# A change to a kernel

A Trainium2 kernel in Tile for eight cores. Each change is traced through the code before it is run; then its result is given, and at the end why.

## The inputs

From the reference program:

~~~python
D_MODEL = 2048
BATCH = 1
SEQ = 256
DEPTH = 1
GRID_W = 64
CTX_LEN = 256
N_HEADS_ATTN = 16
HEAD_DIM = 64
D_ATTN = N_HEADS_ATTN * HEAD_DIM
D_MIX = D_MODEL
D_CONV = D_MIX - D_ATTN
N_CONV_GROUPS = 16
CONV_WIDTH = 3
WIN_H = 8
WIN_W = 16
ROW_BLOCK = 2
D_FF = 5632
ROPE_BASE = 10000.0
EPS = 1e-6
N_MOD = 9
SPLITS = (D_ATTN, 2 * D_ATTN, 3 * D_ATTN, 3 * D_ATTN + D_CONV, 3 * D_ATTN + 2 * D_CONV)
D_IN = 3 * D_ATTN + 3 * D_CONV
kernel_name = "hybrid_na_shortconv_macaron_dit_layer"
_drawn_inputs = setup_float32
def setup_float32(seed: int = 0) -> dict:
    key = jax.random.key(0)
    ks = jax.random.split(key, 24)
    f32 = jnp.float32
    L, D = DEPTH, D_MODEL
    def nrm(k, shape, s):
        return jax.random.normal(k, shape, f32) * s
    def gain(k, shape):
        return 1.0 + 0.05 * jax.random.normal(k, shape, f32)
    return {
        "x": nrm(ks[0], (BATCH, SEQ, D), 1.0),
        "c": nrm(ks[1], (BATCH, D), 1.0),
        "ctx": nrm(ks[2], (BATCH, CTX_LEN, D), 1.0),
        "c_ctx": nrm(ks[3], (D,), 1.0),
        "w_ada": nrm(ks[4], (L, D, N_MOD * D), 0.5 * D ** -0.5),
        "b_ada": nrm(ks[5], (L, N_MOD * D), 0.02),
        "ff1_norm": gain(ks[6], (L, D)),
        "ff1_w_in": nrm(ks[7], (L, D, 2 * D_FF), D ** -0.5),
        "ff1_w_out": nrm(ks[8], (L, D_FF, D), D_FF ** -0.5),
        "mix_norm": gain(ks[9], (L, D)),
        "w_in": nrm(ks[10], (L, D, D_IN), D ** -0.5),
        "q_norm": gain(ks[11], (L, HEAD_DIM)),
        "k_norm": gain(ks[12], (L, HEAD_DIM)),
        "rpb": nrm(ks[13], (L, N_HEADS_ATTN, 2 * WIN_H - 1, 2 * WIN_W - 1), 0.1),
        "conv_w": nrm(ks[14], (L, CONV_WIDTH, D_CONV), CONV_WIDTH ** -0.5),
        "conv_b": nrm(ks[15], (L, D_CONV), 0.02),
        "out_norm_attn": gain(ks[16], (L, D_ATTN)),
        "out_norm_conv": gain(ks[17], (L, D_CONV)),
        "w_out": nrm(ks[18], (L, D_MIX, D), D_MIX ** -0.5),
        "ff2_norm": gain(ks[19], (L, D)),
        "ff2_w_in": nrm(ks[20], (L, D, 2 * D_FF), D ** -0.5),
        "ff2_w_out": nrm(ks[21], (L, D_FF, D), D_FF ** -0.5),
    }
def setup_float32(seed=0):
    import zlib
    import numpy as np
    out = dict(_drawn_inputs(seed))
    spreads = {}
    factors = {'ff1_norm': 7.116,
     'mix_norm': 2.911,
     'q_norm': 8.0,
     'k_norm': 8.0,
     'rpb': 40.716,
     'conv_b': 64.0,
     'out_norm_attn': 25.79,
     'out_norm_conv': 25.75,
     'ff2_norm': 8.0}
    for name, (base, spread) in spreads.items():
        noise = np.random.default_rng([zlib.crc32(name.encode()), seed]).standard_normal(out[name].shape)
        drawn = base * np.exp(spread * noise) if base else spread * noise
        out[name] = __import__('jax').numpy.asarray(drawn.astype(out[name].dtype))
    for name, factor in factors.items():
        out[name] = (out[name] * factor).astype(out[name].dtype)
    return out
def setup_inputs():
    return {k: jnp.asarray(v).astype(jnp.bfloat16) for k, v in setup_float32(0).items()}
~~~

## The kernel

This version passes the check below. Parts that the changes do not touch are left out, as marked.

~~~python
import numpy as np
import ml_dtypes
import concourse.bass as bass
import concourse.tile as tile
from concourse import mybir
BF = mybir.dt.bfloat16
F32 = mybir.dt.float32
F16 = mybir.dt.float16
HS = 2.0 ** -6
ALU = mybir.AluOpType
ACT = mybir.ActivationFunctionType
AX = mybir.AxisListType
GROUPS = [list(range(8))]
D = 2048
EPS = 1e-6
# ... lines 16 to 28 left out
def _tables():
# ... lines 30 to 33 left out
    cs = np.concatenate([np.cos(ar), np.cos(ar), np.cos(ac), np.cos(ac)], 1)
# ... lines 35 to 38 left out
    kc = np.arange(64)
# ... lines 40 to 49 left out
def kernel(tc, ins, outs):
# ... lines 51 to 64 left out
    ):
        def T(shape, dt=F32, name=None, tag=None, pool=ap, **kw):
            return pool.tile(shape, dt, name=name, tag=tag or name, **kw)
        nbank = [0]
        rot = list(range(8))
        def PS(shape, dt=F32):
            b = rot[nbank[0] % len(rot)]
            nbank[0] += 1
            return pp.tile(shape, dt, name=f"bank{b}", tag=f"bank{b}")
# ... lines 74 to 106 left out
        for cc in range(2):
            nc.sync.dma_start(out=par[12 + 9 * cc:21 + 9 * cc, :], in_=bav[:, bass.ds(pid * 2 + cc, 1), :].rearrange("j c q -> j (c q)"))
        load_ada(0)
        for nm, r0, n in rows:
            nc.gpsimd.dma_start(out=par[r0:r0 + n, :], in_=ins[nm][0].rearrange("(r q) -> r q", q=128))
        nc.gpsimd.dma_start(out=par[8:11, :], in_=ins["conv_w"][0])
        eyf = T([128, 128], F32, "eyf", pool=cp)
        nc.gpsimd.dma_start(out=eyf[:], in_=eyef[:, :])
        w1v = ins["ff1_w_in"][0].rearrange("(k p) (s c) -> p k s c", p=128, s=2)
        w2v = ins["ff2_w_in"][0].rearrange("(k p) (s c) -> p k s c", p=128, s=2)
        def load_ffin(v, nm, ks, ts, after=None):
            for k in ks:
                t = wp.tile([128, 2, 704], BF, name=f"{nm}{k}", tag=f"ffin{k}")
                bulk(t[:], v[:, k, :, bass.ds(pid * 704, 704)], after=after)
                after = None
                ts.append(t)
# ... lines 123 to 138 left out
        def rsqrt(dst, src, scale, bias, shape, nm):
            m = shape[1]
            x = T(shape, F32, f"rqx{nm}")
            y = T(shape, F32, f"rqy{nm}")
            t = T(shape, F32, f"rqt{nm}")
            nc.vector.tensor_scalar(x[:], src, 256.0 * scale, 256.0 * bias, ALU.mult, ALU.add)
            nc.vector.tensor_scalar(t[:].bitcast(I32), x[:].bitcast(I32), 1, None, ALU.logical_shift_right)
            nc.vector.tensor_scalar(y[:].bitcast(I32), t[:].bitcast(I32), -1, 0x5F3759DF, ALU.mult, ALU.add)
            for off in (-3.0, -12.0):
                o = dst if off == -12.0 else y[:]
                if m <= 2:
                    for c in range(m):
                        nc.vector.scalar_tensor_tensor(t[:, c:c + 1], y[:, c:c + 1], y[:, c:c + 1], x[:, c:c + 1], ALU.mult, ALU.mult)
                else:
                    nc.vector.tensor_tensor(t[:], y[:], y[:], ALU.mult)
                    nc.vector.tensor_tensor(t[:], t[:], x[:], ALU.mult)
                nc.vector.scalar_tensor_tensor(o, t[:], off, y[:], ALU.add, ALU.mult)
# ... lines 156 to 162 left out
        def norm_b(xT, i, t):
            t16 = t[:].bitcast(F16)
            for g in range(2):
# ... lines 166 to 169 left out
                (nc.vector.tensor_copy if g else nc.scalar.copy)(xT[:, g * 8:(g + 1) * 8, i * 128:(i + 1) * 128], ps[:])
        xnT = T([128, 16, 256], F16, "xnT")
        cnT = T([128, 16, 256], F16, "cnT")
# ... lines 173 to 175 left out
        pps = PS([128, 32], BF)
        nc.tensor.transpose(pps[:, :30], par[:30, :], ident[:30, :30])
        pt = T([128, 32], F32, "pt", pool=cp)
        nc.vector.tensor_copy(pt[:, :30], pps[:, :30])
        pb1 = T([128, 18], F32, "pb1", pool=cp)
        nc.vector.tensor_scalar(pb1[:], pt[:, 12:30], 1.0, None, ALU.add)
        def ada_mm(j):
            ps = PS([128, 2, 2], F32)
# ... lines 184 to 187 left out
        def bias2(j, b=None):
            src = (pt[:, 12:30] if b is None else b[:]).rearrange("p (c j) -> p j c", c=2)[:, j]
            return src.unsqueeze(2).to_broadcast([128, 2, 2])
        def ada_scale(j, grow, dst, mul=1.0):
            ps = ada_mm(j)
            t = T([128, 2, 2], F32, f"adat{j}")
            nc.vector.tensor_tensor(t[:], ps[:], bias2(j, pb1), ALU.add)
            g = pt[:, grow:grow + 2].unsqueeze(2).to_broadcast([128, 2, 2])
            if mul != 1.0:
                nc.vector.scalar_tensor_tensor(dst, t[:], float(mul), g, ALU.mult, ALU.mult)
            else:
                nc.vector.tensor_tensor(dst, t[:], g, ALU.mult)
        def ada_shift(j, dst):
            ps = ada_mm(j)
            nc.vector.tensor_tensor(dst, ps[:], bias2(j), ALU.add)
        def ada_gate(j, dst, mul):
            ps = ada_mm(j)
            nc.vector.tensor_tensor(dst, ps[:], bias2(j), ALU.add)
            if mul != 1.0:
                nc.vector.tensor_scalar(dst, dst, mul, None, ALU.mult)
        def ag(out, in_, pat, stream=None, extra=()):
            pairs = [(out, in_, pat)] + list(extra)
            with tc.collective(replica_groups=GROUPS, shared_outs=[o for o, _, _ in pairs], sems=1, stream=stream) as cc:
                (recv,) = cc.sems
                n = 0
                for o, i, p in pairs:
                    n += cc.remote_dma_broadcast_einops(o, i, remote_sem=recv, repeat=p, sizes={"a": 4, "p": 16} if "(a p)" in p else None)
                cc.wait_inc(recv, n, acquire=[o for o, _, _ in pairs])
        def ag2(out, in_, out2, in2, mid=None):
            with tc.collective(replica_groups=GROUPS, shared_outs=[out, out2], sems=2) as cc:
                r0, r1 = cc.sems
                n0 = cc.remote_dma_broadcast_einops(out, in_, remote_sem=r0, repeat="R p f -> S p R f")
                if mid:
                    mid()
                n1 = cc.remote_dma_broadcast_einops(out2, in2, remote_sem=r1, repeat="R p f -> S p R f")
                cc.wait_inc(r0, n0, acquire=[out])
                cc.wait_inc(r1, n1, acquire=[out2])
        def a2a(out, in_, stream=None):
            with tc.collective(replica_groups=GROUPS, shared_outs=[out], sems=1, stream=stream) as cc:
                (recv,) = cc.sems
                n = cc.remote_dma_broadcast_einops(out, in_, remote_sem=recv, rearrange="R p S f -> S p R f")
                cc.wait_inc(recv, n, acquire=[out])
# ... lines 230 to 237 left out
        qkg = T([128, 2], BF, "qkg", pool=cp)
        for j, nm in enumerate(("q_norm", "k_norm")):
            for hh in range(2):
                nc.gpsimd.dma_start(out=qkg[hh * 64:(hh + 1) * 64, j:j + 1], in_=ins[nm][0].rearrange("(p o) -> p o", o=1))
        bias = T([128, 2, 2, 256], BF, "bias", pool=cp)
        rp = ins["rpb"]
        for qt in range(2):
            for h in range(2):
                for a in range(2):
                    off = h * 465 + (7 - (2 * qt + 1 - a)) * 31 + 15 - 63
                    src = bass.AP(rp[:].tensor, off, [[1, 64], [31, 4], [1, 64]])
                    nc.gpsimd.dma_start(out=bias[a * 64:(a + 1) * 64, qt, h, :].rearrange("p (r c) -> p r c", r=4), in_=src)
        def modulate_k(dst, src, mods, k, v):
            g, b = mods[:, k // 2, k % 2, v:v + 1], mods[:, k // 2, k % 2, 2 + v:3 + v]
            if k % 2:
                return nc.scalar.activation(dst, src, ACT.Identity, bias=b, scale=g)
            return nc.vector.tensor_scalar(dst, src, g, b, ALU.mult, ALU.add)
# ... lines 255 to 258 left out
        hidx = T([128, 6, 256], F16, "hidx")
        hidc = T([128, 6, 256], F16, "hidc")
        nc.vector.memset(hidx[64:128, 5, :], 0.0)
        nc.vector.memset(hidc[64:128, 5, :], 0.0)
        def silu_to(src, n, nm, p=128):
            t = T([128, n], F32, nm, tag={"s5x": "s50", "s5c": "s51"}.get(nm, nm))
            nc.scalar.activation(t[:p], src, ACT.Silu)
            return t
        def swiglu(dst, s, lo, hi):
            nc.vector.scalar_tensor_tensor(dst[0:64], lo, HS, s[0:64], ALU.mult, ALU.mult)
            if hi is not None:
                nc.vector.scalar_tensor_tensor(dst[64:128], hi, HS, s[64:128], ALU.mult, ALU.mult)
        nbank[0] = 0
        banks = [PS([128, 512], F32) for _ in range(6)]
# ... lines 273 to 277 left out
        load_ffin(w1v, "w1_", range(4, 5), w1, after=m1_here)
        ct = [T([128, 2048], BF, f"ct{i}", tag=f"rcv{i}") for i in range(2)]
        bulk(ct[0][:], ins["ctx"][0, 0:128, :])
        load_ffin(w1v, "w1_", range(5, 8), w1)
        bulk(ct[1][:], ins["ctx"][0, 128:256, :])
        load_ffin(w1v, "w1_", range(8, 16), w1)
        xs = T([128, 2, 256], BF, "xs")
        csd = T([128, 2, 256], BF, "csd")
        nc.sync.dma_start(out=xs[:], in_=ins["x"][0].rearrange("(t p) c -> p t c", p=128)[:, :, bass.ds(pid * 256, 256)])
        nc.sync.dma_start(out=csd[:], in_=ins["ctx"][0].rearrange("(t p) c -> p t c", p=128)[:, :, bass.ds(pid * 256, 256)])
# ... lines 288 to 290 left out
        w1o = [wp.tile([128, 2, 2048], BF, name=f"w1o{i}", tag=f"wq{i}") for i in range(2)] + w1o
# ... lines 292 to 294 left out
        wo = wp.tile([128, 16, 256], BF, name="wo", tag="wo")
# ... lines 296 to 299 left out
        wmix = [wp.tile([128, 16, 2, 128], BF, name=f"wmix{i}", tag=f"wm{i}") for i in range(3)]
# ... lines 301 to 305 left out
        for k in range(16):
# ... lines 307 to 313 left out
            for i in range(5):
                nc.tensor.matmul(banks[i][:, 0:256], lhsT=lhs_in(w1, k, i), rhs=hx[:, k, :], start=(k == 0), stop=(k == 15), skip_group_check=True)
                nc.tensor.matmul(banks[i][:, 256:512], lhsT=lhs_in(w1, k, 5 + i), rhs=hx[:, k, :], start=False, stop=(k == 15), skip_group_check=True)
            nc.tensor.matmul(banks[5][:, 0:256], lhsT=lhs_in(w1, k, 10), rhs=hx[:, k, :], start=(k == 0), stop=(k == 15), skip_group_check=True)
# ... lines 318 to 327 left out
        class FFIn:
            def __init__(self, w, h, n, nm):
                self.w, self.h, self.n, self.nm = w, h, n, nm
                ps = PS([128, n], F32)
# ... lines 332 to 335 left out
            def pair(self, i, dst, dst5):
                n = self.n
                ps = PS([128, 2, n], F32)
# ... lines 339 to 342 left out
                swiglu(dst, s, self.prev, ps[0:64, 1, :])
# ... lines 344 to 347 left out
        for i in range(5):
            ffc.pair(i, hidc[:, i, :], hidc[:, 5, :])
        class FF2In:
            def __init__(self, w, h, n, nm):
                self.w, self.h, self.n, self.nm = w, h, n, nm
                ps = PS([128, n + 1], F32)
# ... lines 354 to 356 left out
            def begin(self, rb):
                n, self.rb, ps = self.n, rb, self.ps0
                bi = T([128, 1], F32, f"ffb5{self.nm}")
                nc.scalar.copy(bi[:], ps[:, n:n + 1])
                t = T([128, n], F32, f"fft5{self.nm}", tag="cgs")
                nc.vector.tensor_tensor(t[:], ps[:, 0:n], rb, ALU.mult)
                self.prev = (t[64:128], bi[64:128])
                self.s5 = T([128, n], F32, f"s5{self.nm}", tag=f"s5{self.nm[-1]}")
                nc.scalar.activation(self.s5[0:64], t[0:64], ACT.Silu, bias=bi[0:64], scale=1.0)
            def pair(self, i):
                n = self.n
                ps = PS([128, 2, n + 1], F32)
# ... lines 369 to 372 left out
            def finish(self, i, ps, dst, dst5):
                n = self.n
                bi = T([128, 2], F32, f"ffb{i % 3}")
                nc.scalar.copy(bi[:], ps[:, :, n])
                t = T([128, 2, n], F32, f"fft{i % 3}", tag=("ta0", "tb0", "tc0")[i % 3])
                nc.vector.tensor_tensor(t[:], ps[:, :, 0:n], self.rb.unsqueeze(1).to_broadcast([128, 2, n]), ALU.mult)
                s = T([128, n], F32, f"sil{i % 3}h", tag=f"sil{i % 2}")
                nc.scalar.activation(s[:], t[:, 0, :], ACT.Silu, bias=bi[:, 0:1], scale=1.0)
                nc.vector.scalar_tensor_tensor(dst[0:64], self.prev[0], self.prev[1], s[0:64], ALU.add, ALU.mult)
                nc.vector.scalar_tensor_tensor(dst[64:128], t[0:64, 1, :], bi[0:64, 1:2], s[64:128], ALU.add, ALU.mult)
                self.prev = (t[64:128, 1, :], bi[64:128, 1:2])
                if i == 4:
                    nc.vector.scalar_tensor_tensor(dst5[0:64], self.prev[0], self.prev[1], self.s5[0:64], ALU.add, ALU.mult)
        def shard_T(src, nm):
            o = T([128, 2, 256], F32, nm)
            ps = PS([128, 2, 256], BF)
            for h in range(2):
                for t in range(2):
                    nc.tensor.transpose(ps[:, h, t * 128:(t + 1) * 128], src[:, t, h * 128:(h + 1) * 128], ident)
            nc.vector.tensor_copy(o[:], ps[:])
            return o
        xTs = shard_T(xs, "xTs")
        cTs = shard_T(csd, "cTs")
        def ff1_out_part(hid, half, snd, Ss):
            for S in Ss:
                d = S * 2 + half
                ps = PS([128, 256], F32)
                for k in range(6):
                    nc.tensor.matmul(ps[:], lhsT=w1o[k // 2][:, k % 2, d * 128:(d + 1) * 128], rhs=hid[:, k, :], start=(k == 0), stop=(k == 5))
                (nc.vector.tensor_copy if S % 2 else nc.scalar.copy)(snd[:, S, :], ps[:])
        def resid(dst, rcv, base, gate):
            nc.vector.tensor_tensor(rcv[:, 0:4, :], rcv[:, 0:4, :], rcv[:, 4:8, :], ALU.add)
            nc.vector.tensor_tensor(rcv[:, 0:2, :], rcv[:, 0:2, :], rcv[:, 2:4, :], ALU.add)
            nc.vector.tensor_tensor(rcv[:, 0, :], rcv[:, 0, :], rcv[:, 1, :], ALU.add)
            nc.vector.scalar_tensor_tensor(dst, rcv[:, 0, :], gate, base, ALU.mult, ALU.add)
        def stats_col(dst, srcs, n):
            m = n // 128
            ps = PS([128, m], F32)
            for t in range(m):
                for i, q in enumerate(srcs):
                    nc.tensor.matmul(ps[:, t:t + 1], lhsT=q[:, t * 128:(t + 1) * 128], rhs=ones[:, 0:1], start=(i == 0), stop=(i == len(srcs) - 1))
            nc.vector.tensor_copy(dst, ps[:])
        def rstd_cols(r8, m, nm):
            r = T([128, m], F32, f"rc{nm}")
            nc.vector.tensor_reduce(r[:], r8.rearrange("p r m -> p m r"), AX.X, ALU.add)
            rsqrt(r[:], r[:], HS * HS / D, HS * HS * EPS, [128, m], f"c{nm}")
            return r
        def bcast_cols(dst, r, m, nm):
            ps = PS([128, m, 128], F32)
            for j in range(m):
                dg = T([128, 128], F32, f"dg{j}")
                nc.vector.tensor_scalar(dg[:], eyf[:], r[:, j:j + 1], None, ALU.mult)
                nc.tensor.matmul(ps[:, j, :], lhsT=onesf[:], rhs=dg[:], start=True, stop=True)
            nc.scalar.copy(dst, ps[:])
        FT = {"x": "xnT", "c": "cnT", "f0": "tok0", "f1": "tok1"}
        class Share:
# ... lines 429 to 435 stand in the diff
            def shift(self, sh):
                nc.vector.tensor_copy(self.xb[:, :, self.n:self.n + 2], sh.unsqueeze(2).to_broadcast([128, 2, 2]))
            def half(self, h, x1, gm):
                nc.vector.tensor_scalar(self.xb[:, h, 0:self.n], x1, gm, None, ALU.mult)
                nc.scalar.activation(self.sq[:, h, :], x1, ACT.Square)
            def bufs(self):
                self.r8 = T([128, 8, self.m], F32, f"r8{self.nm}")
                self.col = T([128, self.m], F32, f"col{self.nm}")
            def stats(self):
                stats_col(self.col[:], [self.sq[:, 0, :], self.sq[:, 1, :]], self.n)
            def ap(self, h=None):
                if h is None:
                    return self.full[:].rearrange("p r h f -> p r (h f)"), self.xb[:].rearrange("p h f -> p (h f)")
                return self.full[:, :, h, :], self.xb[:, h, :]
            def rstd(self):
                return rstd_cols(self.r8[:], self.m, self.nm)
        gate1 = T([128, 2, 2], F32, "gate1")
        g2 = T([128, 2, 2], F32, "g2")
        s2 = T([128, 2, 2], F32, "s2")
        ada_gate(2, gate1[:], 0.5 / HS)
        ada_scale(4, 2, g2[:], HS)
        ada_shift(3, s2[:])
        for qt in range(2):
            nc.vector.tensor_tensor(bias[:, qt], bias[:, qt], mask.unsqueeze(1).to_broadcast([128, 2, 256]), ALU.add)
        GA = "R p f -> S p R f"
        A2 = "R p S f -> S p R f"
        x1 = xTs
        x1c = cTs
        shx = Share(256, "x")
        shx.shift(s2[:, :, 0])
        shc = Share(256, "c")
        shc.shift(s2[:, :, 1])
        rx = [T([128, 8, 256], F16, f"rcvx{h}", tag=f"rcv{h}") for h in range(2)]
        rc = [T([128, 8, 256], F16, f"rcvc{h}", tag=f"tok{h}") for h in range(2)]
        cx = tc.collective(replica_groups=GROUPS, sems=9,
                           shared_outs=[t[:] for t in rx + rc] + [shx.full[:], shx.r8[:], shc.full[:], shc.r8[:]])
        cc = cx.__enter__()
        sm = cc.sems
        LO, HI = range(4), range(4, 8)
        def send(hid, half, rcv, sem, mid=None):
            snd = T([128, 8, 256], F16, f"snd{half}")
            ff1_out_part(hid, half, snd, LO)
            if mid:
                mid()
            ff1_out_part(hid, half, snd, HI)
            return cc.remote_dma_broadcast_einops(rcv[half][:], snd[:], remote_sem=sem, rearrange=A2)
        n = send(hidx, 0, rx, sm[0])
        cc.wait_inc(sm[0], n, acquire=[rx[0][:]])
        n = send(hidx, 1, rx, sm[1])
        resid(x1[:, 0, :], rx[0], xTs[:, 0, :], gate1[:, 0, 0:1])
        shx.half(0, x1[:, 0, :], g2[:, 0, 0:1])
        cc.wait_inc(sm[1], n, acquire=[rx[1][:]])
        def x_res():
            resid(x1[:, 1, :], rx[1], xTs[:, 1, :], gate1[:, 1, 0:1])
            shx.half(1, x1[:, 1, :], g2[:, 1, 0:1])
            o, i = shx.ap()
# ... lines 492 to 521 stand in the diff
            ps = PS([128, 257], F32) if ps is None else ps
            for k in ks:
                nc.tensor.matmul(ps[:], lhsT=wmix[s // 2][:, k, s % 2, :], rhs=h[:, k, 0:257], start=(k == 0), stop=(k == 15))
            return ps
        def scaled(ps, rb, nm, tag):
            b = T([128, 1], F32, f"b{nm}")
            nc.scalar.copy(b[:], ps[:, 256:257])
            t = T([128, 256], F32, f"t{nm}", tag=tag)
            nc.vector.tensor_tensor(t[:], ps[:, 0:256], rb, ALU.mult)
            return t, b
        def head_a(ps, rb, j, nm, tag, dt):
            t, b = scaled(ps, rb, nm, tag)
            sq = T([128, 256], BF, f"hsq{nm}")
            nc.scalar.activation(sq[:], t[:], ACT.Square, bias=b[:], scale=1.0)
            g = T([128, 256], dt, f"hg{nm}")
            nc.vector.tensor_scalar(g[:], t[:], b[:], qg[:, j:j + 1], ALU.add, ALU.mult)
            return g, sq
        def head_ss(sq):
            ps = PS([128, 256], F32)
            nc.tensor.matmul(ps[:], lhsT=blk, rhs=sq[:], start=True, stop=True)
# ... lines 542 to 548 stand in the diff
            nc.tensor.matmul(ps[:], lhsT=perm16[:], rhs=g[:], start=True, stop=True)
            return ps
        def head_rot(g, pr, r, dst, ta, tb):
            t1 = T([128, 256], F32, "rot1", tag=ta)
# ... lines 553 to 559 stand in the diff
            t, b = scaled(ps, rb, nm, tag)
            vb = T([128, 256], BF, f"vb{nm}")
            nc.scalar.activation(vb[:], t[:], ACT.Identity, bias=b[:], scale=1.0)
            def fin():
                pv = PS([128, 2, 128], BF)
                for tt in range(2):
                    nc.tensor.transpose(pv[:, tt, :], vb[:, tt * 128:(tt + 1) * 128], ident)
                nc.scalar.copy(vv[:, t0:t0 + 2, :], pv[:])
            return fin
        qp = proj(0, hmx)
        bcast_cols(rbx[:].rearrange("p (a b) -> p a b", a=2), rcx, 2, "rx")
        kp = proj(1, hmx)
        gq, sqq = head_a(qp, rbx[:], 0, "q", "ta0", F16)
        resid(x1c[:, 1, :], rc[1], cTs[:, 1, :], gate1[:, 1, 1:2])
# ... lines 574 to 599 stand in the diff
        load_ada(8)
# ... lines 601 to 626 stand in the diff
        gate3 = T([128, 2, 2], F32, "gate3")
        g2s = T([128, 2, 2], F32, "g2s")
        UNITS = [(qt, h) for qt in range(2) for h in range(2)]
# ... lines 630 to 649 stand in the diff
            nc.vector.reciprocal(sums[:, i:i + 1], sums[:, i:i + 1])
            dgs[u] = T([128, 128], F16, f"sdg{i}")
            nc.vector.tensor_scalar(dgs[u][:], ident16[:], sums[:, i:i + 1], None, ALU.mult)
        def soft_c(u):
            qt, h = u
# ... lines 655 to 661 stand in the diff
            po = [PS([128, 128], F32) for _ in range(2)]
            for h in range(2):
                for kt in range(4):
# ... lines 665 to 673 stand in the diff
        c8 = T([128, 8, 2], F32, "c8")
        ccol = T([128, 2], F32, "ccol")
        cvs = T([128, 256], BF, "cvs")
# ... lines 677 to 719 stand in the diff
        nc.vector.tensor_scalar(g2s[:], gate2[:], SQC, None, ALU.mult)
        shf = [Share(128, f"f{t}") for t in range(2)]
# ... lines 722 to 730 stand in the diff
                for r in range(8):
# ... lines 732 to 750 stand in the diff
        ns = []
        for t in range(2):
# ... lines 753 to 800 stand in the diff
            lo2.append(lf)
            pst = PS([128, 256], F32)
# ... lines 803 to 808 stand in the diff
            seq += [(hid2[t][1][:, r, a, :], w2o[(3 + a) // 2][:, (3 + a) % 2, r, :]) for a in range(2) for r in range(8)]
            seq += [(lo2[t][:, a, :], w2l[:, a, :]) for a in range(4)]
            for i, (l, r) in enumerate(seq):
                nc.tensor.matmul(ps[:], lhsT=l, rhs=r, start=(i == 0), stop=(i == len(seq) - 1))
            ot = T([128, 256], F32, f"ot{t}", tag=f"ta{t}")
            nc.vector.tensor_tensor(ot[:], ps[:], gtok[:], ALU.mult)
            ob = T([128, 256], BF, f"ob{t}")
            nc.vector.tensor_tensor(ob[:], ot[:], x2tok[:, t, :], ALU.add)
            of = T([128, 8, 256], BF, f"of{t}", tag=f"rcv{t}")
            ag(of[:], ob[:], "R p f -> S p R f")
            nc.sync.dma_start(out=outs[0][0, t * 128:(t + 1) * 128, :], in_=of[:].rearrange("p r f -> p (r f)"))
~~~

## The check

Each version is built for the chip and then run in the instruction-level simulator with its race detector on. The run must end, and the outputs must be finite and agree with the reference within bounds. A version can fail by a data race, a semaphore race, a deadlock, NaN or inf, wrong values, a read of memory that it has not written, or a refusal by the build. The simulator fills memory that was never written with NaN and refuses most reads of bytes that still belong to an earlier tile. Tile gives a tile its slot at its first write; tiles of one tag take their slots in the order in which the code first writes them, while other ready work may be reordered; a deadlock over slots is found when the kernel is built. The race detector takes semaphore waits and drains, with what follows from them, as order. Queue order serves between TensorE's matmuls and transposes, except in the row-tile case below; on another engine it does not order a compute instruction's write after an earlier compute instruction's read, whatever the distance. It also counts as data races, when nothing orders them, two engines on one PSUM bank and 32-partition quadrant, reads included; two matmuls from different row tiles of one tiling mode into one bank and quadrant; and two Pool instructions in which different Q7 cores both read or both write the same 16 partitions, the cores being counted from each operand's start partition. A wait on an engine's compute instruction covers its earlier compute instructions. Most reads of SBUF or PSUM bytes last written under another tensor's name are refused, padding included.

## Change 1, to the kernel above

~~~diff
--- before.py
+++ after.py
@@ -429,7 +429,7 @@
             def __init__(self, n, nm):
                 self.n, self.nm, self.m = n, nm, n // 128
                 self.xb = T([128, 2, n + 2], F16, f"xb{nm}")
-                self.sq = T([128, 2, n], BF, f"sq{nm}", tag="sq")
+                self.sq = T([128, 2, n], BF, f"sq{nm}", tag="hsqq" if nm == "f1" else "sq")
                 self.full = T([128, 8, 2, n + 2], F16, f"full{nm}", tag=FT[nm])
                 self.h = self.full[:].rearrange("p r h f -> p (r h) f")
                 self.bufs()
@@ -492,30 +492,43 @@
             return cc.remote_dma_broadcast_einops(o, i, remote_sem=sm[2], repeat=GA)
         nx = []
         nc0 = send(hidc, 0, rc, sm[4], lambda: nx.append(x_res()))
-        def x_stats():
-            shx.stats()
-            nx.append(cc.remote_dma_broadcast_einops(shx.r8[:], shx.col[:], remote_sem=sm[3], repeat=GA))
-            cc.wait_inc(sm[2], nx[0], acquire=[shx.full[:]])
-            cc.wait_inc(sm[3], nx[1], acquire=[shx.r8[:]])
-            cc.wait_inc(sm[4], nc0, acquire=[rc[0][:]])
-        nc1 = send(hidc, 1, rc, sm[5], x_stats)
         w2 = []
-        load_ffin(w2v, "w2_", range(6), w2)
         hmx = shx.h
+        snd = T([128, 8, 256], F16, "snd1")
+        ff1_out_part(hidc, 1, snd, range(3))
+        shx.stats()
+        nx.append(cc.remote_dma_broadcast_einops(shx.r8[:], shx.col[:], remote_sem=sm[3], repeat=GA))
+        cc.wait_inc(sm[2], nx[0], acquire=[shx.full[:]])
+        cc.wait_inc(sm[4], nc0, acquire=[rc[0][:]])
         resid(x1c[:, 0, :], rc[0], cTs[:, 0, :], gate1[:, 0, 1:2])
         shc.half(0, x1c[:, 0, :], g2[:, 0, 1:2])
         o, i = shc.ap(0)
         nh0 = cc.remote_dma_broadcast_einops(o, i, remote_sem=sm[6], repeat=GA)
+        ff1_out_part(hidc, 1, snd, range(3, 8))
+        nc1 = cc.remote_dma_broadcast_einops(rc[1][:], snd[:], remote_sem=sm[5], rearrange=A2)
+        cc.wait_inc(sm[3], nx[1], acquire=[shx.r8[:]])
         cc.wait_inc(sm[5], nc1, acquire=[rc[1][:]])
-        rcx = shx.rstd()
+        load_ffin(w2v, "w2_", range(6), w2)
+        qg = T([128, 2], F32, "qg")
+        nc.vector.tensor_copy(qg[:, 0:1], qkg[:, 0:1])
+        nc.vector.tensor_scalar(qg[:, 1:2], qkg[:, 1:2], 8.0, None, ALU.mult)
+        zp = T([128, 258], F32, "zp", tag="zp")
+        nc.vector.memset(zp[:], 0.0)
+        eps = {}
+        for nm, v in (("d", HS * HS * EPS), ("h", 64 * EPS), ("o", 1024 * EPS)):
+            eps[nm] = T([128, 1], F32, f"eps{nm}")
+            nc.vector.memset(eps[nm][:], v)
+        def ars(dst, src, scale, nm):
+            nc.scalar.activation(dst, src, ACT.Abs_reciprocal_sqrt, bias=eps[nm][:], scale=scale)
+        def core_sum(r8, m, nm):
+            r = T([128, m], F32, f"cs{nm}")
+            nc.vector.tensor_reduce(r[:], r8.rearrange("p r m -> p m r"), AX.X, ALU.add)
+            return r
+        rcx = core_sum(shx.r8[:], 2, "x")
+        ars(rcx[:], rcx[:], HS * HS / D, "d")
         qT = T([128, 256], F16, "qT")
         kT = T([128, 512], F16, "kT")
         vv = T([128, 4, 128], BF, "vv")
-        qg = T([128, 2], F32, "qg")
-        nc.vector.tensor_copy(qg[:, 0:1], qkg[:, 0:1])
-        nc.vector.tensor_scalar(qg[:, 1:2], qkg[:, 1:2], 8.0, None, ALU.mult)
-        scd = T([128, 1], F32, "scd")
-        nc.vector.memset(scd[:], 64 * EPS)
         rbx = T([128, 256], F32, "rbx")
         def proj(s, h, ks=range(16), ps=None):
             ks = list(ks)
@@ -542,7 +555,7 @@
             return ps
         def head_sqrt(ps, nm, tag):
             r = T([128, 256], F32, f"hr{nm}", tag=tag)
-            nc.scalar.activation(r[:], ps[:], ACT.Sqrt, bias=scd[:], scale=1.0)
+            ars(r[:], ps[:], 1.0, "h")
             return r
         def head_rot_mm(g):
             ps = PS([128, 256], F32)
@@ -553,7 +566,6 @@
             t2 = T([128, 256], F32, "rot2", tag=tb)
             nc.vector.tensor_tensor(t1[:], g[:], rope[:, 0, :], ALU.mult)
             nc.vector.tensor_tensor(t2[:], pr[:], rope[:, 1, :], ALU.mult)
-            nc.vector.reciprocal(r[:], r[:])
             nc.vector.tensor_tensor(t1[:], t1[:], t2[:], ALU.add)
             nc.vector.tensor_tensor(dst, t1[:], r[:], ALU.mult)
         def v_T(ps, rb, nm, tag, t0):
@@ -574,26 +586,26 @@
         shc.half(1, x1c[:, 1, :], g2[:, 1, 1:2])
         o, i = shc.ap(1)
         nh1 = cc.remote_dma_broadcast_einops(o, i, remote_sem=sm[7], repeat=GA)
-        vp = proj(2, hmx)
         prq = head_rot_mm(gq)
         rq = head_sqrt(head_ss(sqq), "q", "tc0")
+        vp = proj(2, hmx)
         gk, sqk = head_a(kp, rbx[:], 1, "k", "ta1", F16)
-        head_rot(gq, prq, rq, qT[:], "tb0", "cgs")
         shc.stats()
         n2 = cc.remote_dma_broadcast_einops(shc.r8[:], shc.col[:], remote_sem=sm[8], repeat=GA)
         cc.wait_inc(sm[6], nh0, acquire=[shc.full[:]])
         cc.wait_inc(sm[7], nh1, acquire=[shc.full[:]])
         cc.wait_inc(sm[8], n2, acquire=[shc.r8[:]])
         cx.__exit__(None, None, None)
+        head_rot(gq, prq, rq, qT[:], "tb0", "cgs")
         conv1 = proj(4, hmx)
         prk = head_rot_mm(gk)
         rk = head_sqrt(head_ss(sqk), "k", "tc1")
         vx_fin = v_T(vp, rbx[:], "vx", "ta0", 0)
         head_rot(gk, prk, rk, kT[:, 0:256], "tb1", "cgs")
         conv2 = proj(5, hmx)
-        conv0 = proj(3, hmx)
         hmc = shc.h
-        rcc = shc.rstd()
+        rcc = core_sum(shc.r8[:], 2, "c")
+        ars(rcc[:], rcc[:], HS * HS / D, "d")
         load_ada(7)
         load_ada(6)
         load_ffin(w2v, "w2_", range(6, 16), w2)
@@ -601,26 +613,20 @@
         w2o = [wp.tile([128, 2, 8, 256], BF, name=f"w2o{i}", tag=f"wq{i}") for i in range(3)]
         w2l = wp.tile([128, 4, 256], BF, name="w2l", tag="w2l")
         w2ov = ins["ff2_w_out"][0].rearrange("(r f) c -> f r c", r=8)
-        c1t, c1b = scaled(conv1, rbx[:], "c1", "tb0")
-        c2t, c2b = scaled(conv2, rbx[:], "c2", "tc0")
-        zp = T([128, 258], F32, "zp", tag="xs")
-        nc.vector.memset(zp[:], 0.0)
-        nc.scalar.activation(c1t[:], c1t[:], ACT.Identity, bias=c1b[:], scale=1.0)
-        nc.vector.scalar_tensor_tensor(zp[:, 1:257], c2t[:], c2b[:], c1t[:], ALU.add, ALU.mult)
         kcp = proj(1, hmc, range(0, 16, 2))
         proj(1, hmc, range(1, 16, 2), kcp)
         vx_fin()
         rbc = T([128, 256], F32, "rbc")
         bcast_cols(rbc[:].rearrange("p (a b) -> p a b", a=2), rcc, 2, "rc")
         vcp = proj(2, hmc)
+        c1t, c1b = scaled(conv1, rbx[:], "c1", "tb0")
+        nc.scalar.activation(c1t[:], c1t[:], ACT.Identity, bias=c1b[:], scale=1.0)
+        c2t, c2b = scaled(conv2, rbx[:], "c2", "tc0")
         gc, sqc_ = head_a(kcp, rbc[:], 1, "kc", "ta1", F32)
-        ssc = head_ss(sqc_)
-        rkc = head_sqrt(ssc, "kc", "tc1")
-        c0t, c0b = scaled(conv0, rbx[:], "c0", "csd")
-        nc.vector.reciprocal(rkc[:], rkc[:])
+        rkc = head_sqrt(head_ss(sqc_), "kc", "tc1")
         nc.vector.tensor_tensor(kT[:, 256:512], gc[:], rkc[:], ALU.mult)
         vc_fin = v_T(vcp, rbc[:], "vc", "ta0", 2)
-        vc_fin()
+        nc.vector.scalar_tensor_tensor(zp[:, 1:257], c2t[:], c2b[:], c1t[:], ALU.add, ALU.mult)
         g3 = T([128, 2, 2], F32, "g3")
         s3 = T([128, 2, 2], F32, "s3")
         gate2 = T([128, 2, 2], F32, "gate2")
@@ -630,20 +636,30 @@
         scb = {u: PS([128, 512], F32) for u in UNITS}
         for u in UNITS:
             nc.tensor.matmul(scb[u][:, 0:256], lhsT=anti, rhs=bias[:, u[0], u[1], :], start=True, stop=False, skip_group_check=True)
-        for u in UNITS:
+        def qk(u, lo):
             qt, h = u
             hp = slice(h * 64, (h + 1) * 64)
-            nc.tensor.matmul(scb[u][:, 0:256], lhsT=qT[hp, qt * 128:(qt + 1) * 128], rhs=kT[hp, 0:256], start=False, stop=True, skip_group_check=True)
-            nc.tensor.matmul(scb[u][:, 256:512], lhsT=qT[hp, qt * 128:(qt + 1) * 128], rhs=kT[hp, 256:512], start=False, stop=True, skip_group_check=True)
+            ks = slice(lo * 256, (lo + 1) * 256)
+            nc.tensor.matmul(scb[u][:, ks], lhsT=qT[hp, qt * 128:(qt + 1) * 128], rhs=kT[hp, ks], start=False, stop=True, skip_group_check=True)
+        mx = T([128, 2, 4], F32, "mx")
+        nm = T([128, 4], F32, "nm")
+        for u in UNITS:
+            qk(u, 0)
+        for i, u in enumerate(UNITS):
+            qk(u, 1)
+        conv0 = proj(3, hmx)
+        vc_fin()
+        for i, u in enumerate(UNITS):
+            nc.vector.tensor_reduce(mx[:, 0, i:i + 1], scb[u][:, 0:256], AX.X, ALU.max, negate=True)
         prt = [T([128, 2, 512], F16, f"pr{qt}", tag=("hidx", "hidc")[qt]) for qt in range(2)]
         sums = T([128, 4], F32, "sums")
         dgs = {}
         def soft_a(u):
             qt, h = u
             i = qt * 2 + h
-            nm = T([128, 1], F32, f"nm{i}")
-            nc.vector.tensor_reduce(nm[:], scb[u][:], AX.X, ALU.max, negate=True)
-            nc.scalar.activation(prt[qt][:, h, :], scb[u][:], ACT.Exp, bias=nm[:], accum_out=sums[:, i:i + 1])
+            nc.vector.tensor_reduce(mx[:, 1, i:i + 1], scb[u][:, 256:512], AX.X, ALU.max, negate=True)
+            nc.vector.tensor_tensor(nm[:, i:i + 1], mx[:, 0, i:i + 1], mx[:, 1, i:i + 1], ALU.min)
+            nc.scalar.activation(prt[qt][:, h, :], scb[u][:], ACT.Exp, bias=nm[:, i:i + 1], accum_out=sums[:, i:i + 1])
         def soft_b(u):
             qt, h = u
             i = qt * 2 + h
@@ -655,7 +671,7 @@
             ps = PS([128, 4, 128], F32)
             for kt in range(4):
                 nc.tensor.matmul(ps[:, kt, :], lhsT=prt[qt][:, h, kt * 128:(kt + 1) * 128], rhs=dgs[u][:], start=True, stop=True)
-            pT = T([128, 4, 128], F16, f"pT{qt}{h}", tag=f"t{'ab'[qt]}{h}")
+            pT = T([128, 4, 128], F16, f"pT{qt}{h}", tag={(0, 0): "tb1", (1, 0): "rbc"}.get(u))
             (nc.vector.tensor_copy if h else nc.scalar.copy)(pT[:], ps[:])
             return pT
         def pv(qt, pts):
@@ -665,9 +681,10 @@
                     nc.tensor.matmul(po[h][:], lhsT=vv[:, kt, :], rhs=pts[h][:, kt, :], start=(kt == 0), stop=(kt == 3))
             asn = T([128, 128], BF, f"asn{qt}")
             asq = T([128, 128], BF, f"asq{qt}")
+            nc.scalar.activation(asn[0:64], po[0][0:64], ACT.Identity, scale=pt[0:64, 6:7])
+            nc.vector.tensor_scalar(asn[64:128], po[1][64:128], pt[64:128, 6:7], None, ALU.mult)
             for h in range(2):
                 hp = slice(h * 64, (h + 1) * 64)
-                nc.vector.tensor_scalar(asn[hp], po[h][hp], pt[hp, 6:7], None, ALU.mult)
                 nc.scalar.activation(asq[hp], po[h][hp], ACT.Square)
             return asn, asq
         cvf = T([128, 8, 256], BF, "cvf", tag="snd0")
@@ -677,43 +694,47 @@
         af = [T([128, 8, 128], BF, f"af{qt}", tag=f"rcv{qt}") for qt in range(2)]
         a8 = [T([128, 8, 1], F32, f"a8{qt}") for qt in range(2)]
         acol = [T([128, 1], F32, f"acol{qt}") for qt in range(2)]
-        cx = tc.collective(replica_groups=GROUPS, shared_outs=[cvf[:], c8[:]] + [t[:] for t in af + a8], sems=4)
+        cx = tc.collective(replica_groups=GROUPS, shared_outs=[cvf[:], c8[:]] + [t[:] for t in af + a8], sems=6)
         cc = cx.__enter__()
         sm = cc.sems
+        yc = T([128, 256], F32, "yc")
         soft_a((0, 0))
         soft_a((0, 1))
         soft_b((0, 0))
+        soft_a((1, 0))
+        soft_b((0, 1))
+        soft_a((1, 1))
         ada_gate(5, gate2[:], 1.0)
-        soft_b((0, 1))
-        soft_a((1, 0))
-        soft_a((1, 1))
+        c0t, c0b = scaled(conv0, rbx[:], "c0", "csd")
         p00, p01 = soft_c((0, 0)), soft_c((0, 1))
         soft_b((1, 0))
         soft_b((1, 1))
+        nc.vector.tensor_scalar(yc[:], zp[:, 0:256], pt[:, 8:9], pt[:, 11:12], ALU.mult, ALU.add)
+        nc.vector.scalar_tensor_tensor(yc[:], zp[:, 1:257], pt[:, 9:10], yc[:], ALU.mult, ALU.add)
         asn, asq = pv(0, (p00, p01))
         n0 = cc.remote_dma_broadcast_einops(af[0][:], asn[:], remote_sem=sm[0], repeat=GA)
+        p10, p11 = soft_c((1, 0)), soft_c((1, 1))
         stats_col(acol[0][:], [asq[:]], 128)
-        n0 += cc.remote_dma_broadcast_einops(a8[0][:], acol[0][:], remote_sem=sm[0], repeat=GA)
-        p10, p11 = soft_c((1, 0)), soft_c((1, 1))
+        n0b = cc.remote_dma_broadcast_einops(a8[0][:], acol[0][:], remote_sem=sm[3], repeat=GA)
+        nc.vector.scalar_tensor_tensor(yc[:], zp[:, 2:258], pt[:, 10:11], yc[:], ALU.mult, ALU.add)
+        nc.vector.scalar_tensor_tensor(yc[:], c0t[:], c0b[:], yc[:], ALU.add, ALU.mult)
         asn, asq = pv(1, (p10, p11))
         n1 = cc.remote_dma_broadcast_einops(af[1][:], asn[:], remote_sem=sm[1], repeat=GA)
-        stats_col(acol[1][:], [asq[:]], 128)
-        n1 += cc.remote_dma_broadcast_einops(a8[1][:], acol[1][:], remote_sem=sm[1], repeat=GA)
-        yc = T([128, 256], F32, "yc")
-        nc.vector.tensor_scalar(yc[:], zp[:, 0:256], pt[:, 8:9], pt[:, 11:12], ALU.mult, ALU.add)
-        nc.vector.scalar_tensor_tensor(yc[:], zp[:, 1:257], pt[:, 9:10], yc[:], ALU.mult, ALU.add)
-        nc.vector.scalar_tensor_tensor(yc[:], zp[:, 2:258], pt[:, 10:11], yc[:], ALU.mult, ALU.add)
-        nc.vector.scalar_tensor_tensor(yc[:], c0t[:], c0b[:], yc[:], ALU.add, ALU.mult)
         nc.vector.tensor_scalar(cvs[:], yc[:], pt[:, 7:8], None, ALU.mult)
         csq = T([128, 256], BF, "csq")
         nc.scalar.activation(csq[:], yc[:], ACT.Square)
         n2 = cc.remote_dma_broadcast_einops(cvf[:], cvs[:], remote_sem=sm[2], repeat=GA)
         ada_scale(7, 4, g3[:], HS)
+        stats_col(acol[1][:], [asq[:]], 128)
+        n1b = cc.remote_dma_broadcast_einops(a8[1][:], acol[1][:], remote_sem=sm[4], repeat=GA)
         stats_col(ccol[:], [csq[:]], 256)
-        n2 += cc.remote_dma_broadcast_einops(c8[:], ccol[:], remote_sem=sm[2], repeat=GA)
-        cc.wait_inc(sm[0], n0, acquire=[af[0][:], a8[0][:]])
-        cc.wait_inc(sm[1], n1, acquire=[af[1][:], a8[1][:]])
-        cc.wait_inc(sm[2], n2, acquire=[cvf[:], c8[:]])
+        n2b = cc.remote_dma_broadcast_einops(c8[:], ccol[:], remote_sem=sm[5], repeat=GA)
+        cc.wait_inc(sm[0], n0, acquire=[af[0][:]])
+        cc.wait_inc(sm[3], n0b, acquire=[a8[0][:]])
+        cc.wait_inc(sm[1], n1, acquire=[af[1][:]])
+        cc.wait_inc(sm[2], n2, acquire=[cvf[:]])
+        cc.wait_inc(sm[4], n1b, acquire=[a8[1][:]])
+        cc.wait_inc(sm[5], n2b, acquire=[c8[:]])
         cx.__exit__(None, None, None)
         ada_shift(6, s3[:])
         SQC = float(np.sqrt(1024.0))
@@ -722,9 +743,8 @@
         for t in range(2):
             shf[t].shift(s3[:, :, 0])
         def norm_rows(dst, r8, m, nm):
-            r = T([128, m], F32, f"nr{nm}")
-            nc.vector.tensor_reduce(r[:], r8.rearrange("p r m -> p m r"), AX.X, ALU.add)
-            rsqrt(r[:], r[:], 1.0, 1024 * EPS, [128, m], f"w{nm}")
+            r = core_sum(r8, m, nm)
+            ars(r[:], r[:], 1.0, "o")
             bcast_cols(dst, r, m, nm)
         def w_out_mm(ps, s, src, tok):
             for h in range(2):
@@ -732,19 +752,20 @@
                     nc.tensor.matmul(ps[:, h, :], lhsT=wo[:, s * 8 + r, h * 128:(h + 1) * 128], rhs=src[:, r, tok], start=(r == 0), stop=(r == 7))
         rra = [T([128, 1, 128], F32, f"rra{t}", tag=f"ta{t}") for t in range(2)]
         pa = [PS([128, 2, 128], F32) for t in range(2)]
+        pc = PS([128, 2, 256], F32)
+        rrc = T([128, 2, 128], F32, "rrc", tag="cgs")
+        xc = T([128, 2, 256], F32, "xc", tag="cTs")
+        x2s = []
         w_out_mm(pa[0], 0, af[0], slice(0, 128))
         norm_rows(rra[0][:], a8[0][:], 1, "a0")
+        w_out_mm(pc, 1, cvf, slice(0, 256))
+        norm_rows(rrc[:], c8[:], 2, "cv")
+        for h in range(2):
+            nc.vector.scalar_tensor_tensor(xc[:, h, :], pc[:, h, :], g2s[:, h, 0:1], rrc[:].rearrange("p a b -> p (a b)"), ALU.mult, ALU.mult)
+        for h in range(2):
+            nc.vector.tensor_tensor(x1[:, h, :], x1[:, h, :], xc[:, h, :], ALU.add)
         w_out_mm(pa[1], 0, af[1], slice(0, 128))
         norm_rows(rra[1][:], a8[1][:], 1, "a1")
-        pc = PS([128, 2, 256], F32)
-        w_out_mm(pc, 1, cvf, slice(0, 256))
-        rrc = T([128, 2, 128], F32, "rrc", tag="cgs")
-        norm_rows(rrc[:], c8[:], 2, "cv")
-        xc = T([128, 2, 256], F32, "xc", tag="cTs")
-        x2s = []
-        for h in range(2):
-            nc.vector.scalar_tensor_tensor(xc[:, h, :], pc[:, h, :], g2s[:, h, 0:1], rrc[:].rearrange("p a b -> p (a b)"), ALU.mult, ALU.mult)
-            nc.vector.tensor_tensor(x1[:, h, :], x1[:, h, :], xc[:, h, :], ALU.add)
         cx = tc.collective(replica_groups=GROUPS, shared_outs=[t[:] for f in shf for t in (f.full, f.r8)], sems=4)
         cc = cx.__enter__()
         sm = cc.sems
@@ -753,48 +774,60 @@
             tok = slice(t * 128, (t + 1) * 128)
             for h in range(2):
                 nc.vector.scalar_tensor_tensor(xc[:, h, tok], pa[t][:, h, :], g2s[:, h, 0:1], rra[t][:, 0, :], ALU.mult, ALU.mult)
+            for h in range(2):
                 nc.vector.tensor_tensor(x1[:, h, tok], x1[:, h, tok], xc[:, h, tok], ALU.add)
+            for h in range(2):
                 shf[t].half(h, x1[:, h, tok], g3[:, h, 0:1])
             x2s.append(x1[:, :, tok])
             o, i = shf[t].ap()
             ns.append(cc.remote_dma_broadcast_einops(o, i, remote_sem=sm[2 * t], repeat=GA))
+        ada_gate(8, gate3[:], 0.5)
+        for t in range(2):
             shf[t].stats()
             ns.append(cc.remote_dma_broadcast_einops(shf[t].r8[:], shf[t].col[:], remote_sem=sm[2 * t + 1], repeat=GA))
         for t in range(2):
-            cc.wait_inc(sm[2 * t], ns[2 * t], acquire=[shf[t].full[:]])
-            cc.wait_inc(sm[2 * t + 1], ns[2 * t + 1], acquire=[shf[t].r8[:]])
+            cc.wait_inc(sm[2 * t], ns[t], acquire=[shf[t].full[:]])
+        for t in range(2):
+            cc.wait_inc(sm[2 * t + 1], ns[2 + t], acquire=[shf[t].r8[:]])
         cx.__exit__(None, None, None)
-        ada_gate(8, gate3[:], 0.5)
+        warm = T([128, 1], F32, "warm")
+        nc.scalar.activation(warm[:], g3[:, 0, 0:1], ACT.Silu)
         for k in range(5):
             bulk(w2o[k // 2][:, k % 2], w2ov[k * 128:(k + 1) * 128, :, bass.ds(pid * 256, 256)])
         for r in range(8):
             bulk(w2l[r * 16:(r + 1) * 16], ins["ff2_w_out"][0, r * 704 + 640:(r + 1) * 704, :].rearrange("(a p) c -> p a c", p=16)[:, :, bass.ds(pid * 256, 256)])
         hid2, lo2 = [], []
         x2tok = T([128, 2, 256], F32, "x2tok", tag="cTs")
+        GTOK = []
+        def gate_rows():
+            gbc = T([128, 2, 128], F32, "gbc", tag="rbx")
+            for h in range(2):
+                nc.vector.tensor_copy(gbc[:, h, :], gate3[:, h, 0:1].to_broadcast([128, 128]))
+            gps = PS([128, 256], F32)
+            for h in range(2):
+                nc.tensor.matmul(gps[:, h * 128:(h + 1) * 128], lhsT=gbc[:, h, :], rhs=eyf[:], start=True, stop=True)
+            gtok = T([128, 256], F32, "gtok", tag="yc")
+            nc.scalar.copy(gtok[:], gps[:])
+            GTOK.append(gtok)
+        rb2 = [T([128, 128], F32, f"rb2{t}") for t in range(2)]
         for t in range(2):
             hs = T([128, 5, 128], BF, f"hs{t}", tag=("hidx", "hidc")[t])
             ls = T([64, 128], BF, f"ls{t}")
             hf_ = [T([128, 8, 3, 128], BF, f"hfa{t}", tag=("xnT", "cnT")[t]), T([128, 8, 2, 128], BF, f"hfb{t}", tag=f"snd{t}")]
             lf = T([128, 4, 128], BF, f"lf{t}", tag=("sq", "csd")[t])
             ff2 = FF2In(w2, shf[t].h, 128, f"f{t}")
-            rb2 = T([128, 128], F32, f"rb2{t}")
             for i in range(5):
                 ps = ff2.pair(i)
                 if i == 0:
-                    bcast_cols(rb2[:].unsqueeze(1), shf[t].rstd(), 1, f"f{t}")
-                    ff2.begin(rb2[:])
+                    if t == 0:
+                        for tt in range(2):
+                            bcast_cols(rb2[tt][:].unsqueeze(1), shf[tt].rstd(), 1, f"f{tt}")
+                    ff2.begin(rb2[t][:])
                 ff2.finish(i, ps, hs[:, i, :], ls)
-                if i == 1 and t == 0:
-                    gbc = T([128, 2, 128], F32, "gbc", tag="rbx")
-                    for h in range(2):
-                        nc.vector.tensor_copy(gbc[:, h, :], gate3[:, h, 0:1].to_broadcast([128, 128]))
-                    gps = PS([128, 256], F32)
-                    for h in range(2):
-                        nc.tensor.matmul(gps[:, h * 128:(h + 1) * 128], lhsT=gbc[:, h, :], rhs=eyf[:], start=True, stop=True)
-                    gtok = T([128, 256], F32, "gtok", tag="yc")
-                    nc.scalar.copy(gtok[:], gps[:])
                 if i == 2:
                     ag(hf_[0][:].rearrange("p r a f -> p r (a f)"), hs[:, 0:3, :].rearrange("p a f -> p (a f)"), "R p f -> S p R f")
+                if i == 3 and t == 0:
+                    gate_rows()
             ag(hf_[1][:].rearrange("p r a f -> p r (a f)"), hs[:, 3:5, :].rearrange("p a f -> p (a f)"), "R p f -> S p R f",
                extra=[(lf[:], ls[:], "R (a p) f -> S (R p) a f")])
             hid2.append(hf_)
@@ -803,6 +836,7 @@
             for h in range(2):
                 nc.tensor.transpose(pst[:, h * 128:(h + 1) * 128], x2s[t][:, h, :], eyf[:])
             nc.scalar.copy(x2tok[:, t, :], pst[:])
+        gtok = GTOK[0]
         for t in range(2):
             ps = PS([128, 256], F32)
             seq = [(hid2[t][0][:, r, a, :], w2o[a // 2][:, a % 2, r, :]) for a in range(3) for r in range(8)]
~~~

### Trace

1. Hunks in order.
 - Share: `sqf1` takes tag `hsqq`.
 - First collective: `send(hidc, 1, ...)` is unrolled into `range(3)` and `range(3, 8)`. The waits on sm[2] to sm[5] move. `eps`, `ars` and `core_sum` are new, `zp` moves here with a tag of its own, and `scd` goes.
 - `head_sqrt` uses `ars`; two reciprocals go.
 - `vp`, `head_rot(gq)`, `conv0`, `scaled(c1, c2, c0)` and `vc_fin` move.
 - Scores: `qk` is split, with new `mx` and `nm`.
 - `pT` tags become `tb1`, `rbc` and own names; `asn` is split over two engines.
 - Second collective: sems 4 to 6, one per payload.
 - `norm_rows` uses `ars`; `pc` moves ahead of `pa[1]`.
 - Third collective: stats follow both halves, `ns` is reindexed, `ada_gate(8)` moves inside.
 - Tail: `warm`, `gate_rows`, and both `rb2` made at t = 0.

2. Tag `sq`. Do `shx.sq` and `shc.sq` overlap? `shx.stats()` now stands before `shc.half(0, ...)`, so the last read of `sqx` precedes the first write of `sqc` in the code. For f0 and f1 both halves now precede both stats; with one tag `sqf1` would wait on stats that come later. `tag="hsqq" if nm == "f1"` separates them. `hsqq` held [128,256] BF, 512 bytes, last read by `head_ss(sqq)`; `sqf1` is [128,2,128] BF, also 512 bytes. `lf0` takes `sq` after `shf[0].stats()`.

3. First collective: could cores wait on one another? Sends: sm[2] (in `x_res`), sm[4], then sm[3]. Waits: `wait_inc(sm[2], nx[0])` and `wait_inc(sm[4], nc0)`. Then sends sm[6] and sm[5], then waits sm[3] and sm[5]. `nx[0]` is appended by the lambda in the earlier send and `nx[1]` by the r8 send. Every wait follows its own send, alike on all cores, so no wait needs a send behind it. Destinations 0 to 2 and 3 to 7 fill all eight of `snd`. `rc[0]` is read by `resid` after its acquire, and `shx.r8` by `core_sum` after sm[3].

4. Arithmetic of `ars`. The old `rsqrt` forms 256·(scale·src + bias). Its steps with -3 and -12 give a factor of 16 on rsqrt(256v), that is rsqrt(v). The new call is 1/sqrt(scale·src + bias), with HS²/D and HS²·EPS for "d" and 1 and 1024·EPS for "o": the same arguments. The heads had sqrt(ss + 64·EPS), then `reciprocal`; both reciprocals, in `head_rot` and for `rkc`, are removed along with the change in `head_sqrt`. No third user of `head_sqrt` is printed. Biases are [128,1] SBUF tiles, memset before use. The Trainium skill (ScalarE page) warns of accuracy for `Rsqrt` and `Reciprocal`; it does not say anything of `Abs_reciprocal_sqrt`. Its support and accuracy remain the open item.

5. PSUM rotation, assuming eight entries in `rot`, numbered from `qp` = 0. rx 1, kp 2, prq 3, ssq 4, vp 5, shc stats 6, conv1 7. prk 8 (bank of qp, already scaled), ssk 9, conv2 10. kcp 11 takes prq's bank; `head_rot(gq, prq, ...)` reads prq earlier. pv of vx 12, rc 13 over vp, vcp 14, ssc 15 over conv1. Is conv1 read by then? `scaled(conv1, ...)` now sits after `vcp` but before `head_ss(sqc_)`, so yes. scb 16 to 19 take the banks of prk, ssk, conv2 and kcp, whose readers all precede. conv0 20, pv of vc 21, ada5 22, soft_c 23 and 24. The last takes scb(0,0), released after `soft_a((0, 0))`. po 25 and 26 take scb(0,1) and scb(1,0). soft_c 27 takes scb(1,1); 28 takes conv0, read by `scaled(conv0, ...)` before. Stats 29, po 30 and 31. No slot waits on a reader that depends on its new tile.

6. Later banks: ada7 32, stats 33 and 34, ada6 35, pa 36 and 37, pc 38, a0 39, cv 40, a1 41, ada8 42. f0 stats 43; f1 stats 44 over pa[0], consumed in the first loop. FF2 ps0 45 over pa[1], pair0 46 over pc, rb2 47 and 48, pairs 49 to 51, `gps` 52, pair4 53 over ps0. ps0 was read in `begin`, and `self.prev` points at SBUF tile `t`. The rotation closes.

7. Scores. `anti` with start=True clears the whole bank's bits and writes 0:256. `qk(u, 0)` adds there; `qk(u, 1)` finds clear bits at 256:512 and overwrites, by the skill's PSUM page. Middle unit (0,1): partitions 64:128, its own bank, so one row tile of the K=64 mode per bank. The vector reductions come after both matmuls in the code, and Tile serializes a same-bank pair of two engines within a tile. With `negate=True` each half gives -max and `ALU.min` gives the negative of the overall maximum, the correct Exp bias. All columns of `mx` and `nm` are written before use.

8. Is the name `nm` clobbered? The `for nm, v` loop and `nm = T(...)` are kernel-scope; `ars`, `core_sum`, `norm_rows` and `scaled` take their own parameter. Only `soft_a` reads the outer one, as the tile.

9. Tags. `pT00` on `tb1` follows the rot1 of `head_rot(gk)`. `pT10` on `rbc` follows `head_a(kcp, rbc)` and `v_T(vcp, rbc)`; both tags are 1024 bytes. `.get(u)` gives None for h = 1, so `tag or name` yields `pT01` and `pT11`. `c1t` on `tb0`, `c2t` on `tc0` and `c0t` on `csd` each follow the earlier readers. `gbc` on `rbx` follows scaled c0, the last reader of `rbx`. `gtok` on `yc` follows `cvs` and `csq`. New space is about 3 KiB (zp, pT01, pT11) less the dropped small tiles; the total cannot be formed with lines left out.

10. `zp` is memset over 258 columns, then 1:257 is overwritten before `yc`; columns 0 and 257 stay zero. In `asn`, ScalarE reads po[0] rows 0:64 and VectorE po[1] rows 64:128, in different banks. The later Square on po[1] shares a bank with the VectorE read, which Tile orders.

11. Second collective: sm[0] to sm[5] carry n0, n1, n2, n0b, n1b, n2b; each has one send and one wait with the matching count and acquire. `stats_col(acol[1][:], [asq[:]], 128)` still sees the second `asq`, and `acol[0]` is computed before `asq` is rebound. Third: `ns` = [full0, full1, r80, r81], matched by `ns[t]` and `ns[2 + t]`.

12. Tail: both `shf[tt].r8` are acquired before the loop. `dg0` is reused twice in turn, each use closed by its matmul. `gtok = GTOK[0]` is set after `gate_rows` ran at t = 0, i = 3. `gate3` is written in the collective, before that. The ada use order 5, 7, 6, 8 is unchanged.

13. Weighing: no slot, semaphore or formula fault was found. The riskiest new access is `sqf1` written before `shf[0].stats()` reads, closed by the `hsqq` tag. Residual risks are the activation function's support and the space sum. The forecast is a pass.

Verdict before the run: it passes the check (chance of passing: 80 in 100).

### Result

The version passed the check.

## Why change 1 passed

A near version deadlocked:

~~~text
concourse.bass_interp.DeadlockException: Deadlock detected!
Tile w2o0_1584 (needed by I-2119, InstDMACopy from kernel.py::76) is waiting for a slot of tag 'wq0' of pool 'wts' (bufs=1); all of that tag's slots are held by ada7_1555.
Tile bank0_1643 (needed by I-1644, InstMatmult from kernel.py::554) is waiting for a slot of tag 'bank0' (without tag= or offset=, a tile's tag is its name) of pool 'ps' (bufs=1); all of that tag's slots are held by bank0_1500.
If the tiles on a line above must be live at the same time, raise bufs= for their tag or give some of them another tag.
[cut]
~~~

From that version to this one:

~~~diff
--- before.py
+++ after.py
@@ -620,9 +620,9 @@
         bcast_cols(rbc[:].rearrange("p (a b) -> p a b", a=2), rcc, 2, "rc")
         vcp = proj(2, hmc)
-        gc, sqc_ = head_a(kcp, rbc[:], 1, "kc", "ta1", F32)
-        rkc = head_sqrt(head_ss(sqc_), "kc", "tc1")
         c1t, c1b = scaled(conv1, rbx[:], "c1", "tb0")
         nc.scalar.activation(c1t[:], c1t[:], ACT.Identity, bias=c1b[:], scale=1.0)
         c2t, c2b = scaled(conv2, rbx[:], "c2", "tc0")
+        gc, sqc_ = head_a(kcp, rbc[:], 1, "kc", "ta1", F32)
+        rkc = head_sqrt(head_ss(sqc_), "kc", "tc1")
         nc.vector.tensor_tensor(kT[:, 256:512], gc[:], rkc[:], ALU.mult)
         vc_fin = v_T(vcp, rbc[:], "vc", "ta0", 2)
~~~

The place most easily broken is the bank rotation. `PS` hands out eight bank tags in turn when `rot` keeps its printed eight entries. From `conv1` the calls run: `conv1`, `prk`, the "k" sum, `conv2`, `kcp`, the `vx_fin` tile, the "rc" broadcast, `vcp`, and then the sum in `head_ss(sqc_)`. That last is the eighth call after `conv1`, so it needs `conv1`'s bank. The line that keeps it right is `c1t, c1b = scaled(conv1, rbx[:], "c1", "tb0")`, standing before `head_ss(sqc_)`: both reads of `conv1` come first and the bank can be released.

The near version put `head_a(kcp, ...)` and `head_ss(sqc_)` ahead of it. Its message says I-1644, an InstMatmult, waits for `bank0_1643` while `bank0_1500` holds bank0. The message places it at line 554, which by the hunk headers is the `lhsT=blk` matmul of `head_ss`. Of the three `head_ss` calls only `head_ss(sqc_)` moves relative to other work between the two versions, and the tile eight `PS` calls before it is `conv1`. The `wq0` line is likely downstream: `ada7` is read only by the later `ada_scale(7, ...)`. Why the scheduler did not move `conv1`'s reads ahead is not shown.

In the kernel before the change, `scaled(conv1, ...)` stood even before `kcp`. The deciding rule, one slot per bank tag, released after its last reader, comes from the code and the message.

The trace in hindsight. The forecast was right. Step 5 decided it: it put "ssc 15 over conv1", asked whether `conv1` was read by then, and closed on `scaled(conv1, ...)` before `head_ss(sqc_)`. The near run confirms that this order matters. The recount of its bank numbers, and of step 6's, agrees, with `rot` at eight entries resting on left-out lines.

Step 4 is false in "No third user of `head_sqrt` is printed": three calls are printed, "q", "k" and "kc". The two removed reciprocals serve all three, so its conclusion stands.

The result settles the space total and the acceptance and accuracy of `Abs_reciprocal_sqrt` in the simulator; on a chip this is not run.

To carry over. When a change moves the readers of a PSUM tile in a kernel that rotates bank tags, count the `PS` calls forward from that tile and check that its last reader stands before the first write of the tile that returns to its bank.
